# A change to a kernel

A Trainium2 kernel in raw Bass. Each change is traced through the code before it is run; then its result is given, and at the end why.

## The inputs

From the reference program:

~~~python
D_MODEL = 1024
BATCH = 1
SEQ = 1024
DEPTH = 1
GRID_W = 64
CTX_LEN = 256
N_MOD = 6
DIFF_HEADS = 4
DIFF_DH = 64
DIFF_VD = 2 * DIFF_DH
ATTN_WIDTH = DIFF_HEADS * DIFF_VD
HY_WIDTH = D_MODEL - ATTN_WIDTH
HY_ORDER = 2
HY_DIRS = 2
HY_EMB_DIM = 33
HY_BANDS = (HY_EMB_DIM - 1) // 2
HY_FILTER_ORDER = 64
HY_DECAY_TARGET = 1e-2
HY_FAST_DECAY_PCT = 0.3
HY_SLOW_DECAY_PCT = 1.5
Q_COLS = DIFF_HEADS * 2 * DIFF_DH
K_COLS = Q_COLS
V_COLS = ATTN_WIDTH
HY_COLS = (HY_ORDER + 1) * HY_WIDTH
IN_COLS = Q_COLS + K_COLS + V_COLS + HY_COLS
MIX_WIDTH = ATTN_WIDTH + HY_WIDTH
D_FF = 2816
SHORT_CONV = 3
ROPE_BASE = 10000.0
QBLOCK = 128
EPS = 1e-6
F32 = jnp.float32
CHUNK = 64
LEFT_CHUNKS = 8
HEAD_DIM = 64
N_HEADS_A = 8
N_HEADS_B = 8
WIDTH_A = N_HEADS_A * HEAD_DIM
WIDTH_B = N_HEADS_B * HEAD_DIM
MAX_REL = 128
N_REL = 2 * MAX_REL + 1
QUERY_BLOCK = 128
CONV_WIDTH = 3
IN_WIDTH = 3 * WIDTH_A + 3 * WIDTH_B + 2 * D_MODEL
_drawn_inputs = setup_inputs
def setup_inputs(seed=0):
    out = dict(first_inputs(seed))
    for name, value in second_inputs(seed + 1).items():
        if name != "x":
            out[name + "_2"] = value
    return out
def setup_inputs(seed=0):
    import zlib
    import numpy as np
    out = dict(_drawn_inputs(seed))
    spreads = {}
    factors = {'b_mod': 3.11,
     'norm_mix': 8.0,
     'norm_ffn': 8.0,
     'lam_q1': 8.0,
     'lam_k1': 8.0,
     'lam_q2': 5.138,
     'lam_k2': 22.221,
     'subln': 8.0,
     'hy_conv_b': 5.324,
     'hy_freq': 8.0,
     'hy_norm': 8.0,
     'ffn_conv_b': 8.0,
     'norm1_g_2': 5.795,
     'q_norm_g_2': 8.0,
     'k_norm_g_2': 8.0,
     'rel_bias_2': 6.343,
     'norm2_g_2': 3.804,
     'ffn_conv_b_2': 7.855}
    for name, (base, spread) in spreads.items():
        noise = np.random.default_rng([zlib.crc32(name.encode()), seed]).standard_normal(out[name].shape)
        drawn = base * np.exp(spread * noise) if base else spread * noise
        out[name] = __import__('jax').numpy.asarray(drawn.astype(out[name].dtype))
    for name, factor in factors.items():
        out[name] = (out[name] * factor).astype(out[name].dtype)
    return out
~~~

## The kernel

This version passes the check below. Parts that the changes do not touch are left out, as marked.

~~~python
from contextlib import ExitStack
import math
import numpy as np
import concourse.bass as bass
from concourse import mybir
F32 = mybir.dt.float32
F32R = mybir.dt.float32r
ALU = mybir.AluOpType
ACT = mybir.ActivationFunctionType
AX = mybir.AxisListType
DFF = 2816
NF = DFF // 128
# ... lines 13 to 81 left out
    def mark(self, *key):
        self.count += self.by
        assert self.final or key not in self.value, key
        assert not self.final or self.value[key] == self.count, key
        self.value[key] = self.count
        return self.sem, self.by
    def at(self, *key):
        assert not self.final or key in self.value, key
        return self.sem, self.value.get(key, self.by)
# ... lines 91 to 94 left out
class Dry:
    def then_inc(self, *a):
        return self
# ... lines 98 to 104 stand in the diff
    def wait_ge(self, sem, value):
        if self.seen.get(id(sem), 0) < value:
            self.seen[id(sem)] = value
            self.x.wait_ge(sem, value)
# ... lines 109 to 115 left out
        self.activation = x.activation
class Vector(Engine):
    def __init__(self, x):
# ... lines 119 to 125 stand in the diff
        self.tensor_tensor, self.memset, self.affine_select, self.dma_start = x.tensor_tensor, x.memset, x.affine_select, x.dma_start
class Sync(Engine):
    def __init__(self, x):
# ... lines 129 to 179 left out
def load_weights(k, e, upto):
    while k.next_load < min(upto + 1, len(k.sched)):
# ... lines 182 to 187 left out
        if b is not None:
# ... lines 189 to 191 left out
            elif before == "unit":
                e.wait_ge(*k.low.at(b, None))
            elif before == "first":
                e.wait_ge(*sums_of(k, b + 1).at(b + 1, "s4"))
                if (b + 1, "m2") in k.pieces.index:
                    e.wait_ge(*k.low.at(b + 1, "m2"))
            elif before in DOWN_KINDS:
# ... lines 199 to 201 left out
                else:
                    e.wait_ge(*k.low.at(b, down_parts(k.sched[b][1], before)[-1]))
            else:
                e.wait_ge(*k.low.at(b, "m4"))
# ... lines 206 to 225 left out
def pair_sums(k, e, j):
    signal = sums_of(k, j)
    a, b, SX = k.RAW[:, k.slot[j - 1], :], k.RAW[:, k.slot[j], :], k.SX
    before = j - 2 if k.sched[j - 2][2] in PRODUCTS else None
    e.wait_ge(*k.raw[k.slot[j - 1]].at(j - 1))
    e.wait_ge(*k.raw[k.slot[j]].at(j))
    if before:
        e.wait_ge(*k.low.at(before, "m5"))
# ... lines 234 to 237 left out
    if before:
        e.wait_ge(*k.low.at(before, "m3"))
# ... lines 240 to 266 left out
def split_high(k, e, upto, done=None):
# ... lines 268 to 270 left out
    while k.next_high <= last:
# ... lines 272 to 282 left out
        e.activation(part_slot(k, p)[0], src, ACT.Copy).then_inc(*k.high.mark(j, x))
def split_low(k, e, upto, done=None):
# ... lines 285 to 287 left out
    while k.next_low <= last:
# ... lines 289 to 296 left out
        e.wait_ge(*k.high.at(j, x))
        e.tensor_tensor(lo, part_source(k, j, x)[0], hi.bitcast(F32), ALU.subtract).then_inc(*k.low.mark(j, x))
# ... lines 299 to 312 left out
def take(k, e, name, i):
# ... lines 314 to 320 left out
    e.wait_ge(*(k.in_table[k.pieces.pos[p] // 2 % N_HL].at(j) if k.sched[j][2] == "table" else k.low.at(j, None)))
    return j, *part_slot(k, k.pieces.index[j, None])
def take_part(k, e, j, x):
    e.wait_ge(*k.low.at(j, x))
# ... lines 325 to 329 left out
def blk(i, n=128):
    return slice(i * n, (i + 1) * n)
# ... lines 332 to 342 left out
def pe_start(k, e):
    s, PS, H = k.start, k.PS, k.H
    P = k.pairs_start
    free = {b: [] for b in range(8)}
# ... lines 347 to 349 left out
    e.wait_ge(*s.dve.at("ones"))
    e.wait_ge(*s.dve.at("lam_qk", 1))
    e.matmul(PS[:, 6, 0:2], k.ones[0:64, :], k.lt[:, :], start=True, stop=True).then_inc(*s.pe.mark("lam"))
    free[6] = [s.act.at("lam")]
# ... lines 354 to 363 left out
        free[b] = [s.dve.at("arg", i, 0)]
# ... lines 365 to 374 left out
        free[b] = free[b + 1] = [s.dve.at("hw", o, mt)]
# ... lines 376 to 390 left out
        free[6], free[7] = [s.act.at("mod", o)], [s.dve.at("modc", o)]
# ... lines 392 to 453 left out
    s, PS, H = k.start, k.PS, k.H
# ... lines 455 to 538 left out
def dve_start(k, e):
    s, PS, H = k.start, k.PS, k.H
# ... lines 541 to 552 left out
    lamb = k.lamb
# ... lines 554 to 572 left out
    def low(o, mt):
        e.wait_ge(*s.act.at("hi", o, mt))
        e.tensor_tensor(H[:, 1, mt, :], k.eo[:, mt % 2, :], H[:, 0, mt, :].bitcast(F32), ALU.subtract).then_inc(*s.dve.mark("lo", o, mt))
# ... lines 576 to 587 left out
        e.tensor_tensor(eo[:, 512:1024], hw[:, 0:512], hw[:, 512:1024], ALU.subtract).then_inc(*s.dve.mark("odd", o, mt))
# ... lines 589 to 594 left out
    for o in range(2):
# ... lines 596 to 609 left out
        for i in range(8):
# ... lines 611 to 629 left out
            if i == 3 - o:
                at, bias = blk(o, 8), k.small[:, b0 + 8 * o:b0 + 8 * o + 8]
# ... lines 632 to 664 left out
def sp_start(k, e):
    s, A = k.start, k.A
    e.dma_start(k.small[:, :], A["small"][:, :]).then_inc(*k.in_small.mark(0))
    e.dma_start(k.ident[:, :], A["ident"][:, :]).then_inc(*k.in_small.mark(1))
# ... lines 669 to 682 left out
    for i in range(8):
        e.dma_start(k.X[:, i, :], A["xT"][i]).then_inc(*k.in_x[i].mark(0))
# ... lines 685 to 702 left out
    before = k.slots_qkv[key][1]
# ... lines 704 to 709 left out
def pe_qkv(k, e, free):
    s, PS, H, Hc = k.qkv, k.PS, k.H, k.Hc
# ... lines 712 to 726 left out
    free[6], free[7] = [k.start.act.at("mod", 1)], [k.start.dve.at("modc", 1)]
# ... lines 728 to 755 left out
    free[0], free[1] = [s.dve.at("vc")], [s.act.at("vc")]
    def rope(n, h):
# ... lines 758 to 761 left out
        e.matmul(PS[:, 6, :], k.perm[:, :], k.ev[:, sl, blk(h, 512)], start=True, stop=True).then_inc(*s.pe.mark("rope", n, h))
        free[6] = [s.dve.at("rsin", n, h)]
# ... lines 764 to 777 left out
        free[b] = free[b + 1] = [s.act.at("rope", n)]
# ... lines 779 to 797 left out
        free[b] = free[b + 1] = [s.dve.at("hy", n, 1)]
# ... lines 799 to 802 left out
    free[7] = [s.dve.at("modx")]
    return free
def act_qkv(k, e):
    s, PS, H, Hc = k.qkv, k.PS, k.H, k.Hc
# ... lines 807 to 811 left out
    for i in range(8):
        e.wait_ge(*s.dve.at("c", i))
        e.activation(Hc[:, 0, i, :], k.xc[:, i, :], ACT.Identity, bias=k.modc[:, i:i + 1]).then_inc(*s.act.mark("c_hi", i))
# ... lines 815 to 818 left out
    for i in range(0, 8, 2):
        sl = k.slots_qkv["v", i // 2][0]
        e.activation(k.ev[:, sl, 512:1024], PS[:, i + 1, :], ACT.Copy).then_inc(*s.act.mark("v", i))
    split_high(k, e, units[6])
    e.wait_ge(*s.pe.at("vc", 3))
    e.activation(k.ev[:, k.slots_qkv["vc",][0], 512:1024], PS[:, 1, :], ACT.Copy).then_inc(*s.act.mark("vc"))
    for n in range(8):
# ... lines 826 to 829 left out
        e.activation(k.ev[:, sl, :], k.two(P["qk", n]), ACT.Copy, scale=0.125 if n < 4 else 1.0).then_inc(*s.act.mark("rope", n))
    cb, cw = SOFF["hy_conv_b"], SOFF["hy_conv_w"]
    for n in range(12):
# ... lines 833 to 836 left out
        e.activation(o, k.two(P["hy", n]), ACT.Identity, bias=k.small[:, cb + n:cb + n + 1], scale=k.small[:, cw + 12 + n:cw + 13 + n]).then_inc(*s.act.mark("hy", n))
    split_high(k, e, units[27])
def dve_qkv(k, e):
    s, PS, H, Hc = k.qkv, k.PS, k.H, k.Hc
# ... lines 841 to 860 left out
    for i in range(0, 8, 2):
        sl = k.slots_qkv["v", i // 2][0]
        e.tensor_copy(k.ev[:, sl, 0:512], PS[:, i, :]).then_inc(*s.dve.mark("v", i))
# ... lines 864 to 880 left out
    e.tensor_copy(k.ev[:, k.slots_qkv["vc",][0], 0:512], PS[:, 0, :]).then_inc(*s.dve.mark("vc"))
    def rope(n):
# ... lines 883 to 885 left out
        for h in range(2):
            sl = blk(h, 512)
            e.wait_ge(*s.pe.at("rope", n, h))
            e.tensor_tensor(k.ev[:, a, sl], PS[:, 6, :], k.rope[:, 1, sl], ALU.mult).then_inc(*s.dve.mark("rsin", n, h))
        e.wait_ge(*s.dve.at("rsin", n, 1))
        e.tensor_tensor(k.ev[:, a, :], k.ev[:, a, :], k.ev[:, b, :], ALU.add).then_inc(*s.dve.mark("radd", n))
    for n in range(8):
# ... lines 893 to 896 left out
        if n >= 4:
# ... lines 898 to 900 left out
            e.tensor_copy(k.ev[:, sl, 0:256], PS[:, P["kc", n], 0:256]).then_inc(*s.dve.mark("kc", n))
    cw = SOFF["hy_conv_w"]
    mods = iter(range(8, 32))
    for n in range(12):
# ... lines 905 to 909 left out
        o, p = k.ev[:, k.slots_qkv["hy", n][0], :], k.two(P["hy", n])
# ... lines 911 to 918 left out
    e.tensor_tensor(k.modx[:, 16:48], k.mv[:, 0, 16:48], k.small[:, b0 + 16:b0 + 48], ALU.add).then_inc(*s.dve.mark("modx"))
    e.wait_ge(*s.dve.at("modx"))
    e.scalar_tensor_tensor(k.gsc[:, 16:24], k.modx[:, 32:40], 1.0, k.small[:, nf:nf + 8], ALU.add, ALU.mult).then_inc(*s.dve.mark("g_ffn"))
# ... lines 922 to 928 stand in the diff
def pool_qkv(k, e):
    s = k.qkv
    def store(key, dst, src):
        sl = k.slots_qkv[key][0]
        before = k.slots_qkv[key][1]
# ... lines 934 to 939 left out
    for i in range(0, 8, 2):
# ... lines 941 to 943 left out
        store(("v", i // 2), k.d_v[2 + i:4 + i].rearrange("t p n -> p t n"), k.ev[:, sl, :].rearrange("p (t n) -> p t n", t=2))
    e.wait_ge(*s.dve.at("vc"))
    e.wait_ge(*s.act.at("vc"))
    store(("vc",), k.d_v[0:2].rearrange("t p n -> p t n"), k.ev[:, k.slots_qkv["vc",][0], :].rearrange("p (t n) -> p t n", t=2))
    def rope(n):
# ... lines 949 to 952 left out
        e.tensor_tensor(k.ev[:, b, :], k.ev[:, a, :], k.rope[:, 0, :], ALU.mult).then_inc(*s.pool.mark("rcos", n))
        e.wait_ge(*s.dve.at("radd", n))
        store(("rope", n, 0), k.d_q[n] if n < 4 else k.d_k[n - 4][:, 256:1280], k.ev[:, a, :])
    for n in range(8):
        if n:
            rope(n - 1)
        if n >= 4:
            e.wait_ge(*s.dve.at("kc", n))
            store(("kc", n), k.d_k[n - 4][:, 0:256], k.ev[:, k.slots_qkv["kc", n][0], 0:256])
# ... lines 962 to 969 left out
    for n in range(12):
        e.wait_ge(*s.dve.at("hy", n, 1))
        store(("hy", n), k.d_hy[n], k.ev[:, k.slots_qkv["hy", n][0], :])
# ... lines 973 to 977 left out
    e.dma_start(k.xc, k.A["ctxT"].rearrange("k p n -> p k n")).then_inc(*k.in_ctx.mark(1))
    e.dma_start(k.rope[:, :, :], k.A["rope"][:, :, :]).then_inc(*k.in_rope.mark(0))
    e.dma_start(k.perm[:, :], k.A["perm"][:, :]).then_inc(*k.in_rope.mark(1))
# ... lines 981 to 988 stand in the diff
    def claim(b):
        for x in free[b]:
            e.wait_ge(*x)
    def scores(j):
        h, t = j // 8, j % 8
        e.wait_ge(*k.in_head[h % 2].at(h, 2))
        for c, (a, b) in enumerate(CHUNKS):
            for m in range(2):
# ... lines 997 to 1003 stand in the diff
        claim(6)
# ... lines 1005 to 1154 stand in the diff
    e.memset(k.power1[:, :], -0.5).then_inc(*s.pool.mark("power"))
# ... lines 1156 to 1174 stand in the diff
    s, PS, H, QR = k.hyena, k.PS, k.H, k.QR
    def claim(b):
        for x in free[b]:
            e.wait_ge(*x)
    for o in range(2):
        for c, banks in [(0, range(6)), (1, range(6)), (2, range(6)), (0, (6, 7)), (1, (6, 7)), (2, (6, 7)), (3, range(8))]:
            e.wait_ge(*s.dve.at("plus", o, c))
            e.wait_ge(*(s.pool.at("minus", 0, c) if o == 0 and c < 3 else s.dve.at("minus", o, c)))
            for b in banks:
                claim(b)
                x = e.transpose(PS[:, b, blk(c)], mirror_slot(k, c)[:, blk(b)], k.ident[:, :])
                if c == 3:
                    x.then_inc(*s.pe.mark("turn", o, 3, b))
            if c < 3 and banks[-1] == 7:
                x.then_inc(*s.pe.mark("turn", o, c))
# ... lines 1190 to 1216 left out
        for c in range(4):
# ... lines 1218 to 1220 left out
            for ft, pm in order:
# ... lines 1222 to 1228 left out
                if pm and ft == 7:
                    x.then_inc(*s.pe.mark("odd", o, c))
# ... lines 1231 to 1233 left out
def act_hyena(k, e):
    s, PS, H, QR = k.hyena, k.PS, k.H, k.QR
    after(e, *k.att1.every())
    unit = k.unit_hyena
    for o in range(2):
        for b in range(8):
            pm, st = b // 4, b % 4
            if o:
                e.wait_ge(*s.pe.at("inv", 0, 3))
            e.wait_ge(*s.pe.at("turn", o, 3, b))
            e.activation(H[:, 0, 4 + st, blk(pm, 512)], PS[:, b, :], ACT.Copy).then_inc(*s.act.mark("p_hi", o, b))
        for ft in range(8):
# ... lines 1246 to 1248 left out
            e.activation(QR[:, 0, ft, :], k.tp[:, ft % 2, :], ACT.Copy).then_inc(*s.act.mark("q_hi", o, ft))
# ... lines 1250 to 1253 left out
        def square(c):
# ... lines 1255 to 1259 left out
            e.activation(k.tp[:, min(c, 1), :], k.z[:, c, :], ACT.Square).then_inc(*s.act.mark("sq", c))
        for c in range(4):
            e.wait_ge(*s.pe.at("odd", o, c))
            e.activation(k.Hf[:, 1, 4 + c, 0:512], PS[:, 2 * c + 1, :], ACT.Copy).then_inc(*s.act.mark("odd", o, c))
# ... lines 1264 to 1272 left out
    for h in range(2):
        for c in range(4):
            e.wait_ge(*s.dve.at("out", h, c))
            e.activation(H[:, 0, 4 + c, blk(h, 512)], k.z[:, c, blk(h, 512)], ACT.Copy).then_inc(*s.act.mark("hi", h, c))
def dve_hyena(k, e):
    s, PS, H, QR = k.hyena, k.PS, k.H, k.QR
# ... lines 1279 to 1289 left out
    for o in range(2):
        for b in range(8):
            pm, st = b // 4, b % 4
# ... lines 1293 to 1324 left out
        for c in range(4):
            a, b_ = PS[:, 2 * c, :], k.Hf[:, 1, 4 + c, 0:512]
            e.wait_ge(*s.act.at("odd", o, c))
# ... lines 1328 to 1336 left out
            elif c > 1:
                e.wait_ge(*s.act.at("sq", c - 1))
# ... lines 1339 to 1342 left out
    e.wait_ge(*s.act.at("sq", 3))
# ... lines 1344 to 1349 left out
    e.reciprocal(k.rh[:, :], k.rh[:, :]).then_inc(*s.dve.mark("norm_inv"))
# ... lines 1351 to 1360 left out
def pool_hyena(k, e):
    s = k.hyena
    z, tp, kt, H = k.z, k.tp, k.kt, k.H
    after(e, *k.att1.every())
    def load_k(o, ft):
        q = ft % 2
        e.wait_ge(*(s.dve.at("q", o, ft - 2) if ft >= 2 else s.pe.at("turn", o, 2) if ft == 0 else s.pe.at("turn", o, 3, 7)))
# ... lines 1368 to 1390 left out
def sp_hyena(k, e):
# ... lines 1392 to 1395 left out
    e.wait_ge(*k.att1.pe.at("turn", 31, 2))
# ... lines 1397 to 1402 left out
        both = [(n, h) for h in range(2) for n in range(3)] if begun else [(n, h) for n in range(3) for h in range(2)]
# ... lines 1404 to 1412 left out
    s, PS, H = O.s, k.PS, k.H
# ... lines 1414 to 1448 left out
        if O.starts(t) and n not in held or t >= 6:
# ... lines 1450 to 1480 left out
    s, H = O.s, k.H
# ... lines 1482 to 1494 left out
def high(e, O, i, to, x):
    if O.shcol is None:
        return e.activation(to, x, ACT.Copy)
    return e.activation(to, x, ACT.Identity, bias=O.shcol(i))
# ... lines 1499 to 1502 left out
def factor(k, e, O, h):
    s = O.s
    e.wait_ge(*s.pe.at("norm", h))
    e.tensor_scalar(k.rn[:, h, :], k.PS[0:4, 6 + h, 0:128], 1.0 / 1024, EPS, ALU.mult, ALU.add).then_inc(*s.dve.mark("norm", h))
    e.wait_ge(*s.act.at("norm", h))
    e.reciprocal(k.rn[:, h, :], k.rn[:, h, :]).then_inc(*s.dve.mark("norm_inv", h))
def scaled(k, e, O, i, h):
    s, x = O.s, res(k, i, h)
    e.wait_ge(*s.pe.at("spread", h))
    e.wait_ge(*k.st_res[h].at(s, 7))
    e.scalar_tensor_tensor(x, x, O.gcol(i), k.PS[:, 6 + h, :], ALU.mult, ALU.mult).then_inc(*s.dve.mark("o", i, h))
def dve_halves(k, e, O):
    s, PS, H = O.s, k.PS, k.H
    if O.shcol is not None:
        e.tensor_tensor(k.gsc[:, 32:36], k.modx[:, 28:32], k.modx[:, 24:28], ALU.subtract).then_inc(*s.dve.mark("shifts"))
    def low(i):
        e.wait_ge(*s.act.at("hi", i, 0))
        less(e, O, i, H[:, 1, i, 0:512], res(k, i, 0), H[:, 0, i, 0:512].bitcast(F32)).then_inc(*s.dve.mark("lo", i, 0))
# ... lines 1521 to 1627 left out
        self.s, self.up, self.down, self.second, self.gate, self.O, self.first = s, up, down, second, gate, O, first
# ... lines 1629 to 1643 left out
    s, PS, O = F.s, k.PS, F.O
# ... lines 1645 to 1648 left out
        free[b] = [up_left(F, x, i)]
# ... lines 1650 to 1664 left out
    free = half_sum(k, e, O, free, 1)
    pre1(1)
    free = half_spread(k, e, O, free, 1)
# ... lines 1668 to 1681 left out
def act_up(k, e, F):
    s, PS, O = F.s, k.PS, F.O
# ... lines 1684 to 1689 left out
    def middle(i, ab):
# ... lines 1691 to 1703 left out
        e.activation(k.cv2[:, :] if ab else k.hid2[:, i % KEEP, :], k.rows[:, ab, :], ACT.Identity,
                     bias=k.small[:, cb + f:cb + f + 1], scale=w).then_inc(*s.act.mark("middle", i, ab))
# ... lines 1706 to 1762 left out
    s, PS, O = F.s, k.PS, F.O
# ... lines 1764 to 1986 left out
    s, PS = F.s, k.PS
# ... lines 1988 to 2014 left out
        free[d] = [s.dve.at("x", "m3", d)]
# ... lines 2016 to 2040 left out
    before = {"m2": "m1", "m5": "m7", "m4": "m6"}.get(x)
# ... lines 2042 to 2113 left out
def mid_squares(k, e, F, h, d):
# ... lines 2115 to 2118 left out
    for w in range(2):
# ... lines 2120 to 2126 left out
        e.activation(k.accs[:, w, :] if d == 0 else mid_slot(k, d, w), res(k, dt, h), ACT.Square,
                     scale=k.sm("final_norm", dt) if w else 1.0).then_inc(*s.act.mark("sq", h, d, w))
# ... lines 2129 to 2142 left out
        free[b] = [s.dve.at("fac", h, 2 if w else 1)]
# ... lines 2144 to 2149 left out
    s, PS, r, r1 = k.mid, k.PS, k.RR[:, 0, :], mid_r1(k, h)
# ... lines 2151 to 2153 left out
    e.tensor_scalar(r, PS[:, MID_BANKS[0], :], EPS / 1024, EPS * EPS, ALU.mult, ALU.add).then_inc(*s.dve.mark("fac", h, 0))
    e.tensor_scalar(r1, PS[:, MID_BANKS[0], :], 1.0 / 1024, EPS, ALU.mult, ALU.add).then_inc(*s.dve.mark("fac", h, 1))
    e.wait_ge(*s.pe.at("sum", h, 1))
    e.wait_ge(*s.dve.at("fac", h, 0))
    e.scalar_tensor_tensor(r, PS[:, MID_BANKS[1], :], 1.0 / 1024, r, ALU.mult, ALU.add).then_inc(*s.dve.mark("fac", h, 2))
# ... lines 2159 to 2213 left out
    s, PS, H = k.proj2, k.PS, k.H
# ... lines 2215 to 2356 left out
    before = k.slots_proj2[key][1]
# ... lines 2358 to 2360 left out
    sl, before = k.slots_proj2[key]
# ... lines 2362 to 2377 left out
    s, PS = k.proj2, k.PS
# ... lines 2379 to 2390 left out
        free[2] = [s.dve.at("m", i)]
    free = pe_values(k, e, F, 0, free)
    free = pe_values(k, e, F, 1, free)
# ... lines 2394 to 2450 left out
def dve_proj2(k, e):
    s, PS = k.proj2, k.PS
# ... lines 2453 to 2459 left out
    def scale(i, a):
# ... lines 2461 to 2519 left out
    at = k.in_pair[s]
# ... lines 2521 to 2641 left out
def value_sums(g):
    br, p, t = UNITS[2 * g]
    kbs = range(max(0, t - 4) if br == 0 else 0, t + 2)
    cols = {kb: slice(128 if kb > t else 0, 128 if br == 0 and kb == t - 4 else 256) for kb in kbs}
    return [(kb, cols[kb]) for kb in [t] + [kb for kb in kbs if kb != t]]
def pe_att2(k, e, free):
    s, PS = k.att2, k.PS
# ... lines 2649 to 2651 left out
    def scores(u):
        br, p, t = UNITS[u]
        lo, n = span(br, t)
        pn, g, at = 4 * br + p, u // 2, score_at(u)
        e.wait_ge(*k.in_pair[pn % 2].at(pn, 1))
        e.wait_ge(*k.in_q[g % 2].at(g))
        for a in range(0, n, 512):
            w = min(512, n - a)
            for hh in range(2):
                b, r = 2 * hh + (at + a) // 512, slice(64 * hh, 64 * hh + 64)
                claim(b)
                x = e.matmul(PS[:, b, 0:w], k.q2[r, g % 2, blk(t % 2)], k.k2[r, pn % 2, lo * 128 + a:lo * 128 + a + w],
                             start=True, stop=br == 0 or a + w < n)
                free[b] = [s.dve.at("biased", u, hh) if br == 0 else s.act.at("take", u, hh)]
                if br == 0 and a + w == n:
                    x.then_inc(*s.pe.mark("s", u, hh))
        if br:
            e.wait_ge(*k.proj2.act.at("mask"))
            c = at + n - 128
            for hh in range(2):
                e.matmul(PS[:, 2 * hh + c // 512, c % 512:c % 512 + 128], k.identr[:, :], k.maskr[:, :], start=False, stop=True).then_inc(*s.pe.mark("s", u, hh))
    def turn(u, xs):
        br, p, t = UNITS[u]
        for x in xs:
            if x >= len(k.turns_att2[u]):
                continue
            heads, c, w, b, eng = k.turns_att2[u][x]
            claim(b)
            for i, hh in enumerate(heads):
                e.wait_ge(*(s.act.at("exp", u, hh) if br == 0 else s.pool.at("w", u, hh)))
                src = k.E2 if br == 0 else k.Sc
                for q in range(w):
                    y = e.transpose(PS[:, b, blk(w * i + q)], src[:, slot(u, hh), blk(c + q)], k.ident[:, :])
            y.then_inc(*s.pe.mark("turn", u, x))
            free[b] = [turned(k, u, x)]
    def values_of(g, half):
        br, p, t = UNITS[2 * g]
        pn, b = 4 * br + p, values_bank(g)
        sums = value_sums(g)
        m = len(sums) // 2
        if half == 0:
            for u in (2 * g, 2 * g + 1):
                for x in range(len(k.turns_att2[u])):
                    e.wait_ge(*turned(k, u, x))
            claim(b)
        for i, (kb, cols) in list(enumerate(sums))[m * half:m + m * half]:
            for hh in range(2):
                r = slice(64 * hh, 64 * hh + 64)
                x = e.matmul(PS[r, b, cols], k.v2[:, pn % 2, kb, r], k.WT2[:, g % 2, hh, kb, cols], start=(i == 0), stop=(i == 2 * m - 1),
                             skip_group_check=True)
        if half == 0:
            return
        free[b] = [s.dve.at("o", g) if br == 0 else s.dve.at("o_lo", g)]
        if br == 0:
            e.wait_ge(*s.dve.at("inv", 2 * g + 1))
            for i in range(2):
                for hh in range(2):
                    c = 2 * hh + i
                    x = e.matmul(PS[64 * hh:64 * hh + 64, b, blk(2 + i)], k.rr[:, g % 2, c:c + 1].to_broadcast([128, 64]), k.ident[:, :],
                                 start=True, stop=True, skip_group_check=True)
        x.then_inc(*s.pe.mark("pv", g))
# ... lines 2713 to 2724 left out
def act_att2(k, e):
    s, PS, H = k.att2, k.PS, k.H
    st, E, Sc = k.st2, k.E2, k.Sc
    def exponents(u, hh):
        br, p, t = UNITS[u]
        n, sl = span(br, t)[1], slot(u, hh)
        if br == 0:
            ev = E[:, sl, 0:n]
            e.wait_ge(*s.dve.at("max", u, hh))
            if u >= 3:
                e.wait_ge(*s.dve.at("inv", u - 3))
            e.activation(ev, ev, ACT.Exp, bias=st[:, sl, 0:1], accum_out=st[:, sl, 1:2]).then_inc(*s.act.mark("exp", u, hh))
            return
        z = scores_of(k, u, hh)
        slot_free(k, e, u, hh)
        e.wait_ge(*s.pe.at("s", u, hh))
        e.activation(E[:, sl, 0:n], z, ACT.Sigmoid, scale=-1.0).then_inc(*s.act.mark("keep", u, hh))
        e.wait_ge(*s.dve.at("biased", NU // 2 - 1, 1))
        e.activation(Sc[:, sl, 0:n], z, ACT.Sigmoid).then_inc(*s.act.mark("take", u, hh))
    def turn(u, xs):
        for x in xs:
            if x < len(k.turns_att2[u]) and k.turns_att2[u][x][4] == "act":
                to, src = turn_out(k, u, x)
                if u == 0:
                    after(e, *k.st_ev)
                if u >= 4:
                    e.wait_ge(*s.pe.at("pv", u // 2 - 2))
                e.wait_ge(*s.pe.at("turn", u, x))
                e.activation(to, src, ACT.Copy).then_inc(*s.act.mark("turn", u, x))
# ... lines 2754 to 2758 left out
    def high(g):
        br, p, t = UNITS[2 * g]
        if br == 0:
            e.wait_ge(*s.dve.at("o", g))
            src = k.Rb2[:, :]
        else:
            e.wait_ge(*s.pe.at("pv", g))
            src = PS[:, values_bank(g), 0:256]
        e.activation(H[:, 0, 4 * br + p, blk(t // 2, 256)], src, ACT.Copy).then_inc(*s.act.mark("o_hi", g))
# ... lines 2768 to 2790 left out
def dve_att2(k, e):
    s, PS, H = k.att2, k.PS, k.H
    st, E, B = k.st2, k.E2, k.B
    e.wait_ge(*k.proj2.pe.at("m4", NP2 - 1))
    def biased(u, hh):
# ... lines 2796 to 2799 left out
        ev = E[:, sl, 0:n]
# ... lines 2801 to 2825 left out
    def turn(u, xs):
        for x in xs:
            if x < len(k.turns_att2[u]) and k.turns_att2[u][x][4] == "dve":
                to, src = turn_out(k, u, x)
                if u >= 4:
                    e.wait_ge(*s.pe.at("pv", u // 2 - 2))
                e.wait_ge(*s.pe.at("turn", u, x))
                e.tensor_copy(to, src).then_inc(*s.dve.mark("turn", u, x))
    def scale(g):
        e.wait_ge(*s.act.at("r", g))
        e.tensor_tensor(k.Rb2[:, :], PS[:, 6 + g % 2, 0:256], k.Rb2[:, :], ALU.mult).then_inc(*s.dve.mark("o", g))
    def low(g):
        br, p, t = UNITS[2 * g]
        at = blk(t // 2, 256)
        src = k.Rb2[:, :] if br == 0 else PS[:, values_bank(g), 0:256]
        e.wait_ge(*s.act.at("o_hi", g))
        e.tensor_tensor(H[:, 1, 4 * br + p, at], src, H[:, 0, 4 * br + p, at].bitcast(F32), ALU.subtract).then_inc(*s.dve.mark("o_lo", g))
# ... lines 2843 to 2873 left out
def pool_att2(k, e):
    s, E, Sc = k.att2, k.E2, k.Sc
    for u in range(NU + 2):
# ... lines 2877 to 2884 left out
        if u + 1 < NU and UNITS[u + 1][0] == 1:
            n = span(1, UNITS[u + 1][2])[1]
            for hh in range(2):
# ... lines 2888 to 2891 left out
                e.tensor_tensor(tk, tk, E[:, sl, 1:n], ALU.mult).then_inc(*s.pool.mark("w", u + 1, hh))
# ... lines 2893 to 2895 left out
    s, PS, H = k.branch, k.PS, k.H
# ... lines 2897 to 2913 left out
def act_branch(k, e):
    s, H = k.branch, k.H
# ... lines 2916 to 2918 left out
    for n in range(8):
        e.wait_ge(*s.pe.at("br", 7, 1))
        e.wait_ge(*s.pool.at("mixed", n))
        e.activation(H[:, 0, n, :], k.mixed[:, n, :], ACT.Copy).then_inc(*s.act.mark("hi", n))
def dve_branch(k, e):
    s, H = k.branch, k.H
    after(e, *k.att2.every())
    def low(n):
        if n % 3 != 2:
            e.wait_ge(*s.act.at("hi", n))
            e.tensor_tensor(H[:, 1, n, :], k.mixed[:, n, :], H[:, 0, n, :].bitcast(F32), ALU.subtract).then_inc(*s.dve.mark("lo", n))
# ... lines 2930 to 2941 left out
    s, H = k.branch, k.H
# ... lines 2943 to 2960 left out
    free = pe_start(k, e)
    free = pe_qkv(k, e, free)
    free = pe_att1(k, e, free)
    free = pe_hyena(k, e, free)
    free = pe_halves(k, e, k.O1, free)
    free = pe_up(k, e, k.F1, free)
    free = pe_down(k, e, k.F1, free)
    free = pe_proj2(k, e, k.F1, free)
    free = pe_att2(k, e, free)
    free = pe_branch(k, e, free)
    free = pe_halves(k, e, k.O2, free)
    free = pe_up(k, e, k.F2, free)
# ... lines 2973 to 3030 left out
def build(nc, A, OUT):
    with ExitStack() as ctx:
# ... lines 3033 to 3036 left out
        k.start, k.qkv, k.att1, k.hyena = Stage(sem, "start"), Stage(sem, "qkv"), Stage(sem, "att1"), Stage(sem, "hyena")
# ... lines 3038 to 3040 left out
        k.high, k.low = Signal(sem("weights_high")), Signal(sem("weights_low"))
        k.sums, k.sums_dve = Signal(sem("weights_sums")), Signal(sem("weights_sums_dve"))
# ... lines 3043 to 3066 left out
        k.nothing = (k.low.sem, 1)
# ... lines 3068 to 3074 left out
        k.H = keep("H", [128, 2, 8, 1024], F32R)
# ... lines 3076 to 3078 left out
        k.ident, k.ones, k.pick = keep("ident", [128, 128]), keep("ones", [128, 128]), keep("pick", [128, 20])
        k.modx, k.modc, k.gsc = keep("modx", [128, 48]), keep("modc", [128, 16]), keep("gsc", [128, 40])
        k.lamb, k.csl, k.sg, k.lt = keep("lamb", [128, 8]), keep("csl", [128, 8, 2]), keep("sgc", [128, 16]), keep("lt", [64, 2])
        rest = base - (base - place[0]) // 512 * 512
        def stage(at, *tensors):
            out = []
            for name, shape, dt in tensors:
                out.append(nc.alloc_sbuf_tensor_at(name, shape, dt, offset=rest + at))
                at += -(-4 * math.prod(shape[1:]) // 32) * 32
            assert rest + at <= nc.sbuf_usable_end, (name, rest + at)
            return out
        k.X, k.Rx, k.Rc = stage(0, ("Xp", [128, 8, 1024], F32), ("Rx", [128, 1024], F32), ("Rc", [128, 256], F32))
        k.w4, k.dl, k.zf, k.w1, k.w23, k.fcol, k.h3, k.win, k.hw, k.eo, k.ks, k.ko, k.skip = stage(
# ... lines 3092 to 3097 left out
        k.xc0 = k.ko[:, :, :].rearrange("p a n -> p (a n)").rearrange("p (k n) -> p k n", k=8)
        k.q1, k.k1, k.v1, k.Hc, k.rope, k.perm = stage(
            37888, ("q1", [128, 2, 1024], F32), ("k1", [128, 2, 1280], F32), ("v1", [128, 2, 10, 128], F32),
# ... lines 3101 to 3110 stand in the diff
        k.HTf, k.SX, k.s1, k.u2, k.u4, k.rows, k.cv2, k.hs2, k.hid2 = stage(
            0, ("HTf", [128, 3, 2, 4, 512], F32), ("SX", [128, 3, 512], F32), ("s1", [128, 512], F32), ("u2", [128, 512], F32),
            ("u4", [128, 512], F32), ("rows", [128, 2, 1024], F32), ("cvr", [128, 1024], F32), ("hsr", [128, 3, 2, 512], F32R),
            ("hidr", [128, KEEP, 1024], F32))
        k.hs3, = stage(49152, ("hs3", [128, 2, 512], F32R))
        k.s2 = ([k.Hf[:, a, 4 + q, 512:1024] for a in range(2) for q in range(4)] + [k.HTf[:, 0, 0, 3, :], k.HTf[:, 0, 1, 3, :], k.s1[:, :]])
        k.s1pre, k.xt, k.acc2, k.rn = stage(73728, ("s1pre", [128, 6, 512], F32), ("xt", [128, 4, 512], F32),
                                            ("acc2r", [128, 2, 512], F32), ("rn", [4, 2, 128], F32))
        k.q2, k.k2, k.v2, k.Sc, k.E2, k.WT2, k.identr, k.maskr, k.Rb2, k.rr, k.st2 = stage(
# ... lines 3120 to 3123 left out
        k.RR, k.mt, k.accs, k.ev2, k.mask2, k.rq, k.sel = stage(
            55296, ("RR", [128, 3, 512], F32), ("mt", [128, 4, 512], F32), ("accs", [128, 2, 512], F32),
            ("ev2", [128, 6, 1024], F32), ("mask2", [128, 128], F32), ("rq", [32, 128], F32), ("sel", [128, 512], F32))
        k.s1p, k.u2p, k.u4p, k.sqt = stage(55296, ("s1p", [128, 512], F32), ("u2p", [128, 512], F32), ("u4p", [128, 512], F32), ("sqt", [128, 2, 1024], F32))
        k.xs, = stage(61440, ("xs", [128, 2, 1024], F32))
        k.mixed, k.gt = stage(0, ("mixed", [128, 8, 1024], F32), ("gt", [128, 4, 1024], F32))
        k.PS = ctx.enter_context(nc.psum_tensor("PS", [128, 8, 512], F32))
# ... lines 3131 to 3182 left out
def parts(table):
# ... lines 3184 to 3186 left out
    high = rounded(table)
# ... lines 3188 to 3245 left out
        for st in range(4):
# ... lines 3247 to 3312 left out
~~~

## The check

Each version is built for the chip and then run in the instruction-level simulator with its race detector on. The run must end, and the outputs must be finite and agree with the reference within bounds. A version can fail by a data race, a semaphore race, a deadlock, NaN or inf, wrong values, a read of memory that it has not written, or a refusal by the build. The simulator fills memory that was never written with NaN and refuses most reads of bytes that still belong to an earlier tile.

## Change 1, to the kernel above

~~~diff
--- before.py
+++ after.py
@@ -98,7 +98,7 @@
     def op(self, *a, **k):
         return self
     wait_ge = matmul = transpose = activation = tensor_tensor = tensor_scalar = scalar_tensor_tensor = op
-    tensor_copy = tensor_reduce = tensor_tensor_scan = reciprocal = memset = affine_select = dma_start = op
+    tensor_copy = tensor_reduce = tensor_tensor_reduce = tensor_tensor_scan = reciprocal = memset = affine_select = dma_start = op
 class Engine:
     def __init__(self, x):
         self.x, self.seen = x, {}
@@ -119,7 +119,7 @@
         super().__init__(x)
         self.tensor_tensor, self.tensor_scalar, self.scalar_tensor_tensor = x.tensor_tensor, x.tensor_scalar, x.scalar_tensor_tensor
         self.tensor_copy, self.tensor_reduce, self.tensor_tensor_scan = x.tensor_copy, x.tensor_reduce, x.tensor_tensor_scan
-        self.reciprocal, self.memset = x.reciprocal, x.memset
+        self.reciprocal, self.memset, self.tensor_tensor_reduce = x.reciprocal, x.memset, x.tensor_tensor_reduce
 class Gpsimd(Engine):
     def __init__(self, x):
         super().__init__(x)
@@ -922,7 +922,7 @@
 def load_head(k, e, h):
     s = h % 2
     if h >= 2:
-        e.wait_ge(*k.att1.pe.at("pv", 4 * (h - 2) + 3))
+        e.wait_ge(*k.att1.pe.at("pv", 8 * (h - 2) + 7))
     e.dma_start(k.q1[:, s, :], k.d_q[h]).then_inc(*k.in_head[s].mark(h, 0))
     e.dma_start(k.k1[:, s, :], k.d_k[h]).then_inc(*k.in_head[s].mark(h, 1))
     e.dma_start(k.v1[:, s], k.d_v[:, :, blk(h)].rearrange("t p n -> p t n")).then_inc(*k.in_head[s].mark(h, 2))
@@ -981,8 +981,12 @@
 CHUNKS = [(0, 512), (512, 1024), (1024, 1280)]
 def wide(k, m):
     return k.PS[:, 3 * m:3 * m + 3, :].rearrange("p a n -> p (a n)")[:, 0:1280]
-def pair_at(j, n):
-    g, odd = divmod(j - 2 - n, 2)
+def weights_of(k, j, m):
+    if m:
+        return k.E1[:, j % 2, 1, :]
+    return k.E1c[:, :] if j % 3 == 2 else k.E1[:, j % 3, 0, :]
+def pair_of(it, n):
+    g, odd = divmod(it - n, 2)
     return g if not odd and 0 <= g < 16 else None
 def pe_att1(k, e, free):
     s, PS = k.att1, k.PS
@@ -997,7 +1001,7 @@
                 claim(3 * m + c)
                 r = slice(64 * m, 64 * m + 64)
                 x = e.matmul(PS[:, 3 * m + c, 0:b - a], k.q1[r, h % 2, blk(t)], k.k1[r, h % 2, a:b], start=True, stop=True)
-                free[3 * m + c] = [s.act.at("exp", j, m)]
+                free[3 * m + c] = [s.dve.at("max", j, m)]
                 if c == 2:
                     x.then_inc(*s.pe.mark("s", j, m))
     def turn(j, c):
@@ -1005,150 +1009,154 @@
         e.wait_ge(*s.dve.at("w", j))
         n = 4 if c < 2 else 2
         for q in range(n):
-            x = e.transpose(PS[:, 6, blk(q)], k.E1[:, j % 2, 0, blk(4 * c + q)], k.ident[:, :])
+            x = e.transpose(PS[:, 6, blk(q)], weights_of(k, j, 0)[:, blk(4 * c + q)], k.ident[:, :])
         x.then_inc(*s.pe.mark("turn", j, c))
-        free[6] = [(s.dve if c else s.act).at("turn", j, c)]
-    def values_of(g, kbs):
+        free[6] = [turned1(k, j, c)]
+    def values(j, kbs):
         if kbs[0] == 0:
             claim(7)
-        for j in (2 * g, 2 * g + 1):
             for c in range(3):
-                e.wait_ge(*(s.dve if c else s.act).at("turn", j, c))
+                e.wait_ge(*turned1(k, j, c))
         for kb in kbs:
-            x = e.matmul(PS[:, 7, 0:256], k.v1[:, g // 4 % 2, kb, :], k.WT1[:, g % 2, kb, :], start=(kb == 0), stop=(kb == 9))
+            x = e.matmul(PS[:, 7, 0:128], k.WT1[:, j % 2, kb, :], k.v1[:, j // 8 % 2, kb, :], start=(kb == 0), stop=(kb == 9))
         if kbs[-1] == 9:
-            x.then_inc(*s.pe.mark("pv", g))
-            free[7] = [s.act.at("sq", g)]
-    def norms(g):
+            x.then_inc(*s.pe.mark("pv", j))
+            free[7] = [s.act.at("o", j)]
+    def rows_out(g):
         claim(7)
-        if g < 16:
-            for t in range(2):
-                x = e.matmul(PS[:, 7, 256 + t:257 + t], k.sq1[:, g % 2, blk(t)], k.ones[:, 0:1], start=True, stop=True)
-            free[7] = [s.act.at("ss", g)]
-        if g:
-            e.wait_ge(*s.pool.at("r", g - 1))
-            for t in range(2):
-                i = 2 * (g - 1) + t
-                x = e.matmul(PS[:, 7, blk(t)], k.fac1[:, 1, i:i + 1].to_broadcast([128, 128]), k.ident[:, :], start=True, stop=True)
-            free[7] = [s.act.at("r", g - 1)]
-        x.then_inc(*s.pe.mark("norms", g))
+        e.wait_ge(*s.pool.at("o", g))
+        for t in range(2):
+            x = e.transpose(PS[:, 7, 256 + 128 * t:384 + 128 * t], k.O1t[:, (2 * g + t) % 4, :], k.ident[:, :])
+        x.then_inc(*s.pe.mark("out", g))
+        free[7] = [s.act.at("out", g)]
     scores(0)
-    for j in range(37):
-        if j + 1 < 32:
-            scores(j + 1)
-        if j < 32:
-            turn(j, 0)
-        if j >= 4 and j % 2 == 0:
-            norms((j - 4) // 2)
-        g = (j - 2) // 2
-        if 2 <= j < 34 and j % 2:
-            values_of(g, [5, 6, 7])
-        if j < 32:
-            turn(j, 1)
-        if 2 <= j < 34:
-            values_of(g, [8, 9] if j % 2 else [0, 1, 2, 3, 4])
-        if j < 32:
-            turn(j, 2)
+    scores(1)
+    for it in range(36):
+        if 1 <= it < 33:
+            turn(it - 1, 0)
+        if 2 <= it < 34:
+            values(it - 2, [0, 1, 2, 3])
+        if 1 <= it < 33:
+            turn(it - 1, 1)
+        if 2 <= it < 34:
+            values(it - 2, [4, 5, 6, 7, 8, 9])
+        if pair_of(it, 5) is not None:
+            if it < 34:
+                free[7] = []
+            rows_out(pair_of(it, 5))
+        if it + 2 < 32:
+            scores(it + 2)
+        if 1 <= it < 33:
+            turn(it - 1, 2)
     return free
+def turned1(k, j, c):
+    return (k.att1.dve if c == 1 else k.att1.act).at("turn", j, c)
+def turn_out1(k, j, c):
+    n = 4 if c < 2 else 2
+    return k.WT1[:, j % 2, 4 * c:4 * c + n, :], k.PS[:, 6, 0:128 * n].rearrange("p (k n) -> p k n", k=n)
 def act_att1(k, e):
     s, PS, H = k.att1, k.PS, k.H
-    st, E, O, sq = k.st1, k.E1, k.O1t, k.sq1
+    st, O, fac = k.st1, k.O1t, k.fac1
     after(e, *k.qkv.every())
     for n in range(6, 12):
         e.wait_ge(*k.st_ev[k.slots_qkv["hy", n][0]].at("hy", n))
     def exponents(j, m):
-        sj = j % 2
+        sj, ev = j % 2, weights_of(k, j, m)
+        e.wait_ge(*s.dve.at("max", j, m))
+        sums = fac[:, 2, j:j + 1] if m == 0 else st[:, sj, 2:3]
+        e.activation(ev, ev, ACT.Exp, bias=st[:, sj, m:m + 1], scale=-1.0, accum_out=sums).then_inc(*s.act.mark("exp", j, m))
+    def turn(j, c):
         if j >= 2:
-            e.wait_ge(*(s.pe.at("turn", j - 2, 2) if m == 0 else s.dve.at("w", j - 2)))
-        e.wait_ge(*s.dve.at("max", j, m))
-        sums = k.fac1[:, 2, j:j + 1] if m == 0 else st[:, sj, 2:3]
-        e.activation(E[:, sj, m, :], wide(k, m), ACT.Exp, bias=st[:, sj, m:m + 1], accum_out=sums).then_inc(*s.act.mark("exp", j, m))
-    def turn(j):
-        g = j // 2
+            e.wait_ge(*s.pe.at("pv", j - 2))
+        e.wait_ge(*s.pe.at("turn", j, c))
+        e.activation(*turn_out1(k, j, c), ACT.Copy).then_inc(*s.act.mark("turn", j, c))
+    def leave(j):
+        p = PS[:, 7, 0:128]
+        e.wait_ge(*s.pe.at("pv", j))
+        e.activation(k.sq1[:, j % 2, :], p, ACT.Square, accum_out=fac[:, 0, j:j + 1]).then_inc(*s.act.mark("ss", j))
+        if j >= 4:
+            e.wait_ge(*s.pe.at("out", (j - 4) // 2))
+        e.activation(O[:, j % 4, :], p, ACT.Copy).then_inc(*s.act.mark("o", j))
+    def rows_out(g):
+        e.wait_ge(*s.pe.at("out", g))
         if g >= 2:
-            e.wait_ge(*s.pe.at("pv", g - 2))
-        e.wait_ge(*s.pe.at("turn", j, 0))
-        e.activation(k.WT1[:, g % 2, 0:4, blk(j % 2)], PS[:, 6, :].rearrange("p (k n) -> p k n", k=4), ACT.Copy).then_inc(*s.act.mark("turn", j, 0))
-    def leave(g):
-        p = PS[:, 7, 0:256]
-        e.wait_ge(*s.pe.at("pv", g))
-        if g >= 4:
-            e.wait_ge(*s.pool.at("o_lo", g - 4))
-        e.activation(O[:, g % 4, :], p, ACT.Copy).then_inc(*s.act.mark("o", g))
-        if g >= 2:
-            e.wait_ge(*s.pe.at("norms", g - 2))
-        e.activation(sq[:, g % 2, :], p, ACT.Square).then_inc(*s.act.mark("sq", g))
-    def norms(g):
-        e.wait_ge(*s.pe.at("norms", g))
-        if g < 16:
-            e.activation(k.fac1[:, 0, blk(g, 2)], PS[:, 7, 256:258], ACT.Copy).then_inc(*s.act.mark("ss", g))
-        if g:
-            if g >= 3:
-                e.wait_ge(*s.pool.at("o", g - 3))
-            e.activation(k.Rb1[:, (g - 1) % 2, :], PS[:, 7, 0:256], ACT.Copy, scale=k.lamb[:, 4:5]).then_inc(*s.act.mark("r", g - 1))
+            e.wait_ge(*s.pool.at("o_lo", g - 2))
+        e.activation(k.OT1[:, g % 2, :], PS[:, 7, 256:512], ACT.Copy, scale=k.lamb[:, 4:5]).then_inc(*s.act.mark("out", g))
     def high(g):
-        e.wait_ge(*s.pool.at("o", g))
-        e.activation(H[:, 0, g // 4, blk(g % 4, 256)], O[:, g % 4, :], ACT.Copy).then_inc(*s.act.mark("o_hi", g))
+        e.wait_ge(*s.act.at("out", g))
+        e.activation(H[:, 0, g // 4, blk(g % 4, 256)], k.OT1[:, g % 2, :], ACT.Copy).then_inc(*s.act.mark("o_hi", g))
     for m in range(2):
         exponents(0, m)
-    for j in range(38):
-        if pair_at(j, 5) is not None:
-            high(pair_at(j, 5))
-        if pair_at(j, 2) is not None:
-            leave(pair_at(j, 2))
-        if j < 32:
-            turn(j)
-        if 4 <= j < 38 and j % 2 == 0:
-            norms((j - 4) // 2)
-        if j + 1 < 32:
-            for m in range(2):
-                exponents(j + 1, m)
+    for it in range(36):
+        if 1 <= it < 33:
+            turn(it - 1, 0)
+        if it + 1 < 32:
+            exponents(it + 1, 0)
+        if 2 <= it < 34:
+            leave(it - 2)
+        if pair_of(it, 5) is not None:
+            rows_out(pair_of(it, 5))
+        if it + 1 < 32:
+            exponents(it + 1, 1)
+        if 1 <= it < 33:
+            turn(it - 1, 2)
+        if pair_of(it, 5) is not None:
+            high(pair_of(it, 5))
 def dve_att1(k, e):
-    s, PS = k.att1, k.PS
-    st, E, fac = k.st1, k.E1, k.fac1
+    s = k.att1
+    st, fac = k.st1, k.fac1
     after(e, *k.qkv.every())
     for n in range(6, 12):
         e.wait_ge(*k.st_ev[k.slots_qkv["hy", n][0]].at("hy", n))
+    nil = st[:, 0, 7:8]
+    e.memset(nil, 0.0).then_inc(*s.dve.mark("nil"))
+    e.wait_ge(*s.dve.at("nil"))
     def most(j, m):
         e.wait_ge(*s.pe.at("s", j, m))
         if j >= 2:
             e.wait_ge(*s.act.at("exp", j - 2, m))
-        e.tensor_reduce(st[:, j % 2, m:m + 1], wide(k, m), AX.X, ALU.max, negate=True).then_inc(*s.dve.mark("max", j, m))
-    def combine(j):
+        if m and j >= 2:
+            e.wait_ge(*s.dve.at("w", j - 2))
+        elif j >= 3:
+            e.wait_ge(*s.pe.at("turn", j - 3, 2))
+        e.tensor_tensor_reduce(weights_of(k, j, m), wide(k, m), nil.to_broadcast([128, 1280]), -1.0, 3.0e38, ALU.add, ALU.min,
+                               st[:, j % 2, m:m + 1]).then_inc(*s.dve.mark("max", j, m))
+    def factor(j):
         sj = j % 2
         e.wait_ge(*s.act.at("exp", j, 0))
         e.wait_ge(*s.act.at("exp", j, 1))
         e.reciprocal(st[:, sj, 3:4], st[:, sj, 2:3]).then_inc(*s.dve.mark("inv", j))
         e.wait_ge(*s.dve.at("inv", j))
         e.scalar_tensor_tensor(st[:, sj, 4:5], fac[:, 2, j:j + 1], st[:, sj, 3:4], k.lamb[:, 3:4], ALU.mult, ALU.mult).then_inc(*s.dve.mark("lam", j))
+    def combine(j):
+        w = weights_of(k, j, 0)
         e.wait_ge(*s.dve.at("lam", j))
-        e.scalar_tensor_tensor(E[:, sj, 0, :], E[:, sj, 1, :], st[:, sj, 4:5], E[:, sj, 0, :], ALU.mult, ALU.add).then_inc(*s.dve.mark("w", j))
-    def turn(j, c):
-        g = j // 2
-        if g >= 2:
-            e.wait_ge(*s.pe.at("pv", g - 2))
-        n = 4 if c < 2 else 2
-        e.wait_ge(*s.pe.at("turn", j, c))
-        e.tensor_copy(k.WT1[:, g % 2, 4 * c:4 * c + n, blk(j % 2)], PS[:, 6, 0:128 * n].rearrange("p (k n) -> p k n", k=n)).then_inc(*s.dve.mark("turn", j, c))
+        e.scalar_tensor_tensor(w, weights_of(k, j, 1), st[:, j % 2, 4:5], w, ALU.mult, ALU.add).then_inc(*s.dve.mark("w", j))
+    def turn(j):
+        if j >= 2:
+            e.wait_ge(*s.pe.at("pv", j - 2))
+        e.wait_ge(*s.pe.at("turn", j, 1))
+        e.tensor_copy(*turn_out1(k, j, 1)).then_inc(*s.dve.mark("turn", j, 1))
     def squares_of(g):
         at = blk(g, 2)
         e.scalar_tensor_tensor(fac[:, 3, at], fac[:, 2, at], EPS, fac[:, 2, at], ALU.mult, ALU.mult).then_inc(*s.dve.mark("eps", g))
         e.wait_ge(*s.dve.at("eps", g))
-        e.wait_ge(*s.act.at("ss", g))
+        e.wait_ge(*s.act.at("ss", 2 * g + 1))
         e.scalar_tensor_tensor(fac[:, 3, at], fac[:, 0, at], 1.0 / 128, fac[:, 3, at], ALU.mult, ALU.add).then_inc(*s.dve.mark("ss", g))
     for m in range(2):
         most(0, m)
-    for j in range(36):
-        if j < 32:
-            combine(j)
-        if j + 1 < 32:
-            for m in range(2):
-                most(j + 1, m)
-        if j < 32:
-            turn(j, 1)
-            turn(j, 2)
-        if pair_at(j, 2) is not None:
-            squares_of(pair_at(j, 2))
+    for it in range(34):
+        if it + 1 < 32:
+            most(it + 1, 0)
+            most(it + 1, 1)
+        if it < 32:
+            factor(it)
+        if 1 <= it < 33:
+            turn(it - 1)
+        if it < 32:
+            combine(it)
+        if pair_of(it, 3) is not None:
+            squares_of(pair_of(it, 3))
 def pool_att1(k, e):
     s, fac, O, H = k.att1, k.fac1, k.O1t, k.H
     after(e, *k.qkv.every())
@@ -1156,19 +1164,26 @@
     e.wait_ge(*s.pool.at("power"))
     for n in range(3):
         load_table(k, e, n)
+    def scaled(g):
+        at = blk(g, 2)
+        e.wait_ge(*s.dve.at("ss", g))
+        e.tensor_tensor(fac[:, 1, at], fac[:, 3, at], k.power1[:, :], ALU.pow).then_inc(*s.pool.mark("r", g))
+        e.wait_ge(*s.pool.at("r", g))
+        for j in (2 * g, 2 * g + 1):
+            e.wait_ge(*s.act.at("o", j))
+            x = e.tensor_tensor(O[:, j % 4, :], O[:, j % 4, :], fac[:, 1, j:j + 1].to_broadcast([128, 128]), ALU.mult)
+        x.then_inc(*s.pool.mark("o", g))
+    def low(g):
+        e.wait_ge(*s.act.at("o_hi", g))
+        e.tensor_tensor(H[:, 1, g // 4, blk(g % 4, 256)], k.OT1[:, g % 2, :], H[:, 0, g // 4, blk(g % 4, 256)].bitcast(F32),
+                        ALU.subtract).then_inc(*s.pool.mark("o_lo", g))
     for g in range(17):
-        if g and g % 4 == 0 and g < 12:
+        if g in (4, 8):
             load_head(k, e, g // 4 + 1)
         if g < 16:
-            at = blk(g, 2)
-            e.wait_ge(*s.dve.at("ss", g))
-            e.tensor_tensor(fac[:, 1, at], fac[:, 3, at], k.power1[:, :], ALU.pow).then_inc(*s.pool.mark("r", g))
+            scaled(g)
         if g:
-            o, at = O[:, (g - 1) % 4, :], blk((g - 1) % 4, 256)
-            e.wait_ge(*s.act.at("r", g - 1))
-            e.tensor_tensor(o, o, k.Rb1[:, (g - 1) % 2, :], ALU.mult).then_inc(*s.pool.mark("o", g - 1))
-            e.wait_ge(*s.act.at("o_hi", g - 1))
-            e.tensor_tensor(H[:, 1, (g - 1) // 4, at], o, H[:, 0, (g - 1) // 4, at].bitcast(F32), ALU.subtract).then_inc(*s.pool.mark("o_lo", g - 1))
+            low(g - 1)
 def mirror_slot(k, c):
     return k.tp[:, c, :] if c < 2 else k.kt[:, c - 2, :]
 def pe_hyena(k, e, free):
@@ -3101,10 +3116,11 @@
             ("Hc", [128, 2, 8, 256], F32R), ("rope", [128, 2, 1024], F32), ("perm", [128, 128], F32))
         k.xc = k.k1[:, :, :].rearrange("p a n -> p (a n)")[:, 0:2048].rearrange("p (k n) -> p k n", k=8)
         k.ev, k.macc = k.X[:, 0:6], [k.X[:, 6], k.X[:, 7]]
-        k.E1, k.sq1, k.Rb1, k.st1, k.fac1, k.power1 = stage(
-            74752, ("E1", [128, 2, 2, 1280], F32), ("sq1", [128, 2, 256], F32), ("Rb1", [128, 2, 256], F32), ("st1", [128, 2, 8], F32),
+        k.E1, k.sq1, k.st1, k.fac1, k.power1 = stage(
+            74752, ("E1", [128, 2, 2, 1280], F32), ("sq1", [128, 2, 128], F32), ("st1", [128, 2, 8], F32),
             ("fac1", [128, 4, 32], F32), ("power1", [128, 2], F32))
-        k.WT1, k.O1t = stage(0, ("WT1", [128, 2, 10, 256], F32), ("O1t", [128, 4, 256], F32))
+        k.WT1, k.O1t, k.OT1, k.E1c = stage(
+            0, ("WT1", [128, 2, 10, 128], F32), ("O1t", [128, 4, 128], F32), ("OT1", [128, 2, 256], F32), ("E1c", [128, 1280], F32))
         k.QR, k.tp = stage(0, ("QR", [128, 2, 8, 1024], F32R), ("tp", [128, 2, 1024], F32))
         k.z, k.kt, k.rh = stage(74752, ("z", [128, 4, 1024], F32), ("kt", [128, 2, 1024], F32), ("rh", [4, 256], F32))
         k.HT, = stage(0, ("HT", [128, 3, 2, 4, 512], F32R))
~~~

### Trace

1. Hunks in order.
- `Dry`, `Vector`: add `tensor_tensor_reduce`.
- `load_head`: wait becomes `pe pv 8*(h-2)+7`; "pv" is now per unit j.
- `weights_of`: map 1 in `E1[:, j%2, 1]`; map 0 in `E1[:,0,0]`, `E1[:,1,0]`, `E1c` by j%3. `pair_of` replaces `pair_at`.
- `scores`: banks 0-5 freed by `dve max`.
- PE: `values` writes `PS[:,7,0:128]` with `WT1` stationary; `rows_out` transposes `O1t` into `PS[:,7,256:512]`; new loop with `free[7] = []`.
- ACT: exp in place in SBUF; `turn` c=0,2; `leave`, `rows_out` into `OT1`, `high`.
- DVE: `nil` memset; `most` fused; `factor`, `combine`, `turn` c=1.
- Pool: `scaled`, `low`.
- Allocation: `sq1`, `WT1`, `O1t` shrink, `Rb1` goes, `OT1`, `E1c` are new.

2. Space. Offset 0: WT1 10240 + O1t 2048 + OT1 2048 + E1c 5120 = 19456 bytes, below `q1` at 37888. The region is `ev`; ACT, DVE and Pool keep `after(qkv.every())`, and ACT and DVE keep the `st_ev` waits. The 74752 group shrinks. No overlap arises.

3. `most`. One PSUM input `wide`, one SBUF input `nil` broadcast, SBUF outputs; the Trainium skill, "PSUM — Partial Sum Buffer", allows VectorE one tensor input from PSUM. The builder's signature is not printed. Read as out = (s+0)·(-1), min seeded at 3e38, `st` = -max, and the exp gives exp(-1·(-s) - max), as before. `nil` is column 7 of `st[:,0]`, written by the memset and awaited; columns 0-4 are the others in use. Overwrites: m=1 waits `dve w j-2`; m=0 waits `pe turn (j-3,2)`, the last reader of that j%3 buffer; at j=2, m=0 `E1c` is first written. `st[..m]` waits `exp j-2`. Closed.

4. Small statistics. `exp(j,1)` writes `st[sj,2]`, read by `inv(j-2)`: `most(j,1)` waits `w j-2`, marked after `inv j-2`. `st[sj,3:5]` in `factor(j)`: earlier readers `lam`, `w` of j-2 were awaited on DVE by that same wait, issued in trip j-1. `squares_of(g)` reads `fac[:,2]` of 2g, 2g+1, awaited in `factor`, and `fac[:,0]` after `ss 2g+1`.

5. `sq1[:, j%2]` is rewritten by `leave(j)` after `leave(j-2)` on ACT. `pv j` needs `o j-1` (claim, or step 10's chain), which follows `ss j-2` on the ACT counter. Ordered through PE.

6. Bank 6 and `WT1`. Each `turn` claims `turned1` of the previous chunk: (j,0) ACT, (j,1) DVE, (j,2) ACT. `values(j)` first part waits all three. Writers of `WT1[j%2]` wait `pv j-2`. The last `free[6]` is ACT `turn(31,2)`, marked at it=32. Scores claim `max` of j-1, now the only PSUM reader.

7. Bank 7, even trip. it=2: `values(0)` claims the prior free, marks `pv 0`, free = `o 0`. ACT `leave(0)` waits `pv 0`, reads 0:128 twice, marks `o 0` on the later read. it=3: `values(1)` claims `o 0`. Closed.

8. Bank 7, odd trip 5..33. it=5: PE marks `pv 3`, sets `free[7] = []`, then `rows_out(0)` waits only `pool o 0` and writes columns 256:512. ACT at it=5 runs `leave(3)`, which waits `pv 3` (and `out (j-4)//2` for j≥4, an earlier pair) and reads `PS[:,7,0:128]`. Is the PE write ordered with that read? `pool o 0` follows ACT `o 1` only. ACT's `turn(4,0)` and `exp(5,0)` come before `leave(3)`, but PE's transposes wait on neither `o 3` nor `ss 3`, and `leave(3)` does not wait `out 0`; `leave(4)` does. So nothing orders the TensorE write and the ScalarE read. The columns are disjoint, the bank and all 128 partitions are the same. The same page of the Trainium skill states that two engines on one bank and quadrant collide even at disjoint columns, and that guarding goes by bank. This recurs at it=5,7,..,33 (`leave(3)`..`leave(31)` against `rows_out(0)`..`rows_out(14)`).

9. Test for an indirect chain at a middle trip, it=11: `rows_out(3)` waits `pool o 3`, which needs ACT `o 7`, `dve ss 3`, and in Pool order `low(1)` (ACT `o_hi 1`, it=7). `leave(9)` sits at ACT it=11; all those marks are earlier. The other direction: `ss 9` waits `pv 9`, `o 9` waits `out 2`; PE marks `out 3` later. No chain either way. The data itself survives: the group ended at kb=9, and the transposes clear bits, not data.

10. Next claim. it=6 `values(4)` claims ACT `out 0`, which ACT marks after `o 3` in trip 5, so that write is guarded. it=34 has no PE work; it=35 keeps free = `out 14`, and ACT `o 31` (it=33) precedes `out 14`. Closed.

11. `O1t` and `OT1`. `o j` waits `out (j-4)//2`, the PE reader of slot j%4, which itself waited Pool's scaling. `OT1[g%2]` waits `o_lo g-2`, which follows `o_hi g-2`. `high` waits `out g`. Pool scales after `r g` and `o j`. After the transpose partitions are value channels, so `lamb[:,4:5]` applies as before.

12. Deadlock? PE it=5 needs `pool o 0` ← `dve ss 0` (DVE it=3, needs ACT `ss 1` at it=3, `pv 1` at PE it=3). DVE it starts with `most(it+1)`, whose scores PE issued in trip it-1; PE `scores(it+2)` claims `max(it+1)`, whose waits are `turn(it-2,2)` and `w(it-1)`, earlier. ACT `turn(it-1,0)` needs PE trip it, which needs `w(it-1)` from DVE trip it-1. Pool `low(g-1)` follows `scaled(g)`, needing ACT trip 2g+3, where `o_hi g-1` is also marked; ACT `rows_out(g)` at 2g+5 needs `o_lo g-2`, earlier. No cycle there.

13. Head loads. `load_head(2)` at Pool g=4 waits `pv 7`; PE needs it at `scores(16)`, it=14. Pool reaches g=4 after `scaled(3)` (ACT it=9) and `low(2)` (ACT it=9, PE `out 2` at it=9). All before it=14. Head 3 at g=8: ACT it=17, needed at it=22. `pv 7` follows all scores and values of head 0; the PSUM page says matmuls complete in program order. Closed.

14. Weighing. Values, space and liveness hold on the printed lines; acceptance of the new instruction's arguments rests on an unprinted signature. The one open fault is step 8: `free[7] = []` removes the only wait between ACT's read of bank 7 columns 0:128 and PE's transposes into columns 256:512, first at it=5, and the lack of ordering holds on every schedule. A pass would need the detector to compare bytes only or to miss the overlap in time. The forecast is a PSUM bank conflict.

Verdict before the run: it fails with a data race (chance of passing: 25 in 100).

### Result

The version failed with a data race.

~~~text
PsumBankConflict: PSUM bank conflict (core 0): Activation READ(PS) and the earlier PE WRITE(PS) both use PSUM bank 7, partitions 0-31, and nothing orders them: the earlier instruction is PE instruction #1965 and engine Activation is only synchronized with PE instructions through #1963.
Prior Instruction I-2303 :  PE Matmult out=[dt.float32@PS_set+3968:[[4096, 128], [1, 128]]] in=[dt.float32@ident_54_set:[[128, 128], [1, 128]], dt.float32@O1t_92_set+128:[[512, 128], [1, 128]]] start_tensor_calc=True stop_tensor_calc=True is_transpose=True tile_size=(128, 128) tile_position=(0, 0)  update:S[att1_sums]++1
Current Instruction I-22176 : ACT Activation wait:S[att1_sums]>=32 out=[dt.float32@sq1_87_set+128:[[256, 128], [1, 128]], dt.float32@fac1_89_set+3:[[128, 128], [1, 1]]] in=[dt.float32@PS_set+3584:[[4096, 128], [1, 128]], 0, 1, 0] func=ActivationFunctionType.Square  update:S[att1_act_out]++1
~~~

## Trying a fix

Step 8 found this fault. At `it=5` PE #1965 is the second transpose of `rows_out(0)`, at `PS+3968` (bank 7, column 384). ACT's `Square` of `leave(3)` reads `PS+3584` after `pv 3` only, count 32, PE #1963. The transposes must wait for `act o 3`, so `free[7]` has to survive.

~~~diff
--- before.py
+++ after.py
@@ -1042,6 +1042,4 @@
             values(it - 2, [4, 5, 6, 7, 8, 9])
         if pair_of(it, 5) is not None:
-            if it < 34:
-                free[7] = []
             rows_out(pair_of(it, 5))
         if it + 2 < 32:
~~~

`rows_out(g)` now claims `act o 2g+3`, marked after both ACT reads of columns 0:128, so bank 7 is handed over in both directions. The new risk is a cycle: `leave(2g+3)` needs `pv 2g+3`, `out g-1` and, earlier on ACT, `turn(2g+4,0)` and `max(2g+6,0)`, all from PE work issued before the transposes. No cycle follows. What remains is a later fault that the stop at `it=5` hid, perhaps in wrong values or at the hand-over to the next stage. Chance of passing: 84 in 100.

The patched version passed the check.

The run confirms that keeping `free[7]` orders bank 7; the patched version was not run on a chip. The patch cures the fault. "`rows_out(g)` now claims `act o 2g+3`" holds for g up to 14: at `it=35`, `rows_out(15)` claims `act out 14`. What is given up is overlap: PE's in-order `scores(it + 2)` and `turn(it - 1, 2)` also wait behind `leave`. Transposing into bank 6 under its own claims is another place, untried.

## Why change 1 failed

The rule is on the Trainium skill's page "PSUM — Partial Sum Buffer": two engines must be kept apart per bank and quadrant, even at disjoint columns. Before the change, `norms` claimed bank 7 behind `act sq g`, after both ACT reads.

A chip would be harmed where the accesses overlap in time: that page reports error 1004 for a TensorE write against a ScalarE read, with colliding readers mostly getting wrong data.

The trace in hindsight. Step 8 decided it and named the reported pair. Step 9 rightly excluded an indirect chain.

Step 9 goes too far in one sentence: "The data itself survives" holds only without overlap in time.

Step 3 guessed the unprinted `tensor_tensor_reduce` semantics. The patched version keeps that call and passed, which settles it for the simulator. Step 14's doubt about a byte-only detector is settled: it compares banks.

To carry over. When a change clears a bank's wait list so that TensorE can write other columns of a PSUM bank, list every ScalarE or VectorE access to that bank that could still be in flight and find the semaphore, or the chain of semaphores, that orders each against the new write, one way or the other. Disjoint columns in the same bank and 32-partition quadrant do not count as separation.
